# A change to a kernel

A Trainium2 kernel in raw Bass. Each change is traced through the code before it is run; then its result is given, and at the end why.

## The inputs

From the reference program:

~~~python
D_MODEL = 2048
BATCH = 1
SEQ = 1024
DEPTH = 1
D_MIX = D_MODEL
D_HGRN = D_MIX // 2
D_GLA = D_MIX - D_HGRN
HGRN_DK = 128
HGRN_HEADS = D_HGRN // HGRN_DK
HGRN_DV = D_HGRN // HGRN_HEADS
GLA_HEADS = 4
GLA_DK_TOTAL = D_GLA // 2
GLA_DK = GLA_DK_TOTAL // GLA_HEADS
GLA_DV = D_GLA // GLA_HEADS
GLA_GATE_RANK = 16
GLA_GATE_TAU = 16.0
PLE_DIM = 256
CHUNK = 64
EPS = 1e-6
IN_SPLITS = [D_HGRN, D_HGRN, D_HGRN, D_HGRN,
             GLA_DK_TOTAL, GLA_DK_TOTAL, D_GLA, D_GLA,
             GLA_GATE_RANK]
D_IN = sum(IN_SPLITS)
kernel_name = "hgrn2_gla_parallel_heads_ple"
_drawn_inputs = setup_inputs
def setup_inputs(seed: int = 0) -> dict:
    key = jax.random.key(seed)
    ks = jax.random.split(key, 16)
    f32 = jnp.float32
    nrm = lambda k, shape, s: (jax.random.normal(k, shape, f32) * s)
    gain = lambda k, shape: 1.0 + 0.02 * jax.random.normal(k, shape, f32)
    return {
        "x": jax.random.normal(ks[0], (BATCH, SEQ, D_MODEL), f32),
        "p": jax.random.normal(ks[1], (DEPTH, BATCH, SEQ, PLE_DIM), f32),
        "norm_mix_w": gain(ks[2], (DEPTH, D_MODEL)),
        "w_in": nrm(ks[3], (DEPTH, D_MODEL, D_IN), D_MODEL ** -0.5),
        "hgrn_lb": nrm(ks[4], (DEPTH + 1, D_HGRN), 0.1),
        "gla_gate_w2": nrm(ks[5], (DEPTH, GLA_GATE_RANK, GLA_DK_TOTAL), GLA_GATE_RANK ** -0.5),
        "gla_gate_b": nrm(ks[6], (DEPTH, GLA_DK_TOTAL), 0.01),
        "hgrn_norm_w": gain(ks[7], (DEPTH, D_HGRN)),
        "gla_norm_w": gain(ks[8], (DEPTH, D_GLA)),
        "w_out": nrm(ks[9], (DEPTH, D_MIX, D_MODEL), D_MIX ** -0.5),
        "ple_proj": nrm(ks[10], (DEPTH, PLE_DIM, D_MODEL), PLE_DIM ** -0.5),
        "ple_norm_w": gain(ks[11], (DEPTH, D_MODEL)),
        "ple_gate_norm_w": gain(ks[12], (DEPTH, D_MODEL)),
        "ple_gate_w": nrm(ks[13], (DEPTH, D_MODEL, D_MODEL), D_MODEL ** -0.5),
        "ple_gate_b": nrm(ks[14], (DEPTH, D_MODEL), 0.01),
        "final_norm_w": gain(ks[15], (D_MODEL,)),
    }
def setup_inputs(seed=0):
    import zlib
    import numpy as np
    out = dict(_drawn_inputs(seed))
    spreads = {}
    factors = {'norm_mix_w': 3.28,
     'hgrn_lb': 8.0,
     'gla_gate_b': 30.002,
     'hgrn_norm_w': 86.989,
     'gla_norm_w': 91.462,
     'ple_norm_w': 200.0,
     'ple_gate_norm_w': 64.0,
     'ple_gate_b': 200.0,
     'final_norm_w': 20.712}
    for name, (base, spread) in spreads.items():
        noise = np.random.default_rng([zlib.crc32(name.encode()), seed]).standard_normal(out[name].shape)
        drawn = base * np.exp(spread * noise) if base else spread * noise
        out[name] = __import__('jax').numpy.asarray(drawn.astype(out[name].dtype))
    for name, factor in factors.items():
        out[name] = (out[name] * factor).astype(out[name].dtype)
    return out
~~~

## The kernel

This version passes the check below. Parts that the changes do not touch are left out, as marked.

~~~python
from contextlib import ExitStack
import numpy as np
import concourse.bass as bass
from concourse import mybir
F32 = mybir.dt.float32
F32R = mybir.dt.float32r
U8 = mybir.dt.uint8
ALU = mybir.AluOpType
ACT = mybir.ActivationFunctionType
AX = mybir.AxisListType
P = 128
SEQ, D = 1024, 2048
KT = D // P
HALVES = 2
TH = SEQ // HALVES
C = 128
NC_ = TH // C
LEVELS = 7
NH, NG = 8, 4
HEADS = NH + NG
PLE = 256
RANK = 16
EPS = 1e-6
# ... lines 24 to 27 left out
TOKEN_TILES = 6
SLABS_H, SLABS_G = 4, 6
I_SLABS = NH * SLABS_H + NG * SLABS_G
E_SLABS, E_TILES = 2, HALVES * KT
OUT_SLABS = 28
GATE_SLABS = OUT_SLABS
# ... lines 34 to 37 left out
S_OUT = E_SLABS + HALVES * I_SLABS
S_GATE = S_OUT + OUT_SLABS
HK = KT // 2
# ... lines 41 to 55 left out
G_TILES = [gate_tile(n, j) + (n, j) for n in range(GATE_SLABS) for j in range(2) if gate_tile(n, j)]
G_NO = {(n, j): q for q, (h, c, n, j) in enumerate(G_TILES)}
TOKEN_FIRST = HK
def part_done(n, j=1):
    return tile_done(t_of(S_OUT)) + 2 * n + j
def gate_done(n, j=1):
    return part_done(OUT_SLABS + n, j)
# ... lines 63 to 70 left out
        return (HK if a in (22, 20) else 0) + k
# ... lines 72 to 78 left out
def slab_columns():
# ... lines 80 to 84 left out
    cols = []
# ... lines 86 to 93 left out
class Steps:
    def __init__(self, eng, sem, spacer):
        self.eng, self.sem, self.n, self.spacer = eng, sem, 0, spacer
    def mark(self, ins):
        ins.then_inc(self.sem, 1)
        self.n += 1
    def wait(self):
        if self.n:
            self.eng.wait_ge(self.sem, self.n)
# ... lines 103 to 111 left out
def build(nc, x_feat, p, slabs, w_glr, w2, vec, lb_rows, masks, restart, ident_d, out, e_scratch, y_scratch, w_sums, t_sums, h_kept, h_signed, e_ready):
    with ExitStack() as ctx:
# ... lines 114 to 117 left out
        act_hi = sb("act_hi", [P, KT, TH], F32R)
        act_lo = sb("act_lo", [P, KT, TH], F32R)
        feat = sb("feat", [P, KT, TH])
        w_hi = [sb(f"w_hi{i}", [P, 2, 1024], F32R) for i in range(2)]
        w_lo = [sb(f"w_lo{i}", [P, 2, 1024], F32R) for i in range(2)]
        w_raw = [sb(f"w_raw{j}", [P, 1024]) for j in range(2)]
        work = sb("work", [P, 22, TH])
# ... lines 125 to 138 left out
        ident = sb("ident", [P, P])
        ones = sb("ones", [P, P])
# ... lines 141 to 171 left out
        mask_f32 = work[:, 17:21, :].rearrange("p n t -> p (n t)")[:, 0:LEVELS * TH // 2]
        glr_raw = work[:, 17:21, :].rearrange("p n t -> p (n t)")[:, 4 * TH - KT * RANK:]
# ... lines 174 to 179 left out
        r_h = [glr_t, state_h[:, 0:TH]]
        f_r = [glr_t]
        e_in = [unit(16), unit(19), unit(18)]
        e_back = [unit(20), unit(21), unit(18), r_e0[:, :]]
        t_in = [restart_sb[:, :], glr_t, unit(16), unit(19)] + [feat[:, 4 + u, :] for u in range(4)]
        gate_t = [state_g[:, TH:2 * TH], x_lv2[:, :], state_h[:, TH:2 * TH]]
        sq = [unit(17), unit(21)]
        h_in = [glr_r[:, :].bitcast(F32), None, unit(20)]
        def tile(h, c):
            return (feat if h == 0 else work)[:, bass.ds(c, 1), :].rearrange("p o n -> p (o n)")
        def gate_at(h, c):
            return ((feat, work)[h] if h == c // HK else (work, feat)[h])[:, c if h == c // HK else (c + HK) % KT, :]
# ... lines 192 to 194 left out
        h_in[1] = glr_all[:, 0:TH].bitcast(F32)
        early = [e_in, [unit(17), unit(20), unit(21)]]
# ... lines 197 to 200 left out
        g_vec = vecs[:, 32 + 3 * HEADS:32 + 3 * HEADS + 3 * KT]
# ... lines 202 to 209 left out
        o_ss, o_var, o_r, o_tmp = small[:, 36:40], small[:, 40:44], small[:, 44:48], small[:, 48:52]
        def bank(name):
            return ctx.enter_context(nc.psum_tensor(name, [P, 512], F32))
        acc = [bank("acc0"), bank("acc1")]
        lv_ps = [bank("lv0"), bank("lv1")]
        so_ps = [bank("so0"), bank("so1")]
# ... lines 216 to 229 stand in the diff
        ROWS_X, ROWS_E, ROWS_H, ROWS_F = (1, 2), (3, 4), (5, 6), (7, 8)
        rows_ps = {1: lv_ps[0], 2: lv_ps[1], 3: so_ps[0], 4: so_ps[1], 5: lv_ps[0], 6: lv_ps[1], 7: so_ps[1]}
        const_loaded, glrw_loaded = sem("const_loaded"), sem("glrw_loaded")
        const_ready = sem("const_ready")
        lb_arg, lb_exp = sem("lb_arg"), sem("lb_exp")
        first_loaded = sem("first_loaded")
# ... lines 236 to 239 left out
        w_hi_ready, w_lo_ready = sem("w_hi_ready"), sem("w_lo_ready")
        act_hi_ready, act_lo_ready = sem("act_hi_ready"), sem("act_lo_ready")
# ... lines 242 to 250 left out
        acc_ready = sem("acc_ready")
# ... lines 252 to 283 left out
        rows_ready, rvar_ready, ry0_ready = sem("rows_ready"), sem("rvar_ready"), sem("ry0_ready")
# ... lines 285 to 287 left out
        f_scaled, out_stored = sem("f_scaled"), sem("out_stored")
        tok_ready, tok_factor, tok_scaled = sem("tok_ready"), sem("tok_factor"), sem("tok_scaled")
        diag_ready, fbc_ready = sem("diag_ready"), sem("fbc_ready")
        cols_hi, cols_lo = sem("cols_hi"), sem("cols_lo")
        z_arg, z_sig = sem("z_arg"), sem("z_sig")
        z_sum, z_sq, z_var, z_y0 = sem("z_sum"), sem("z_sq"), sem("z_var"), sem("z_y0")
# ... lines 294 to 314 left out
        LATE_SCALES = range(8, KT)
# ... lines 316 to 322 left out
        out_banks = [acc[0], acc[1], tr_ps, ms_ps]
        out_free = [acc_free[0], acc_free[1], sem("tr_free"), sem("ms_free")]
# ... lines 325 to 332 left out
        def gate_place(n, j):
            return n % 2 * 2 + j
        def gate_turn(n):
            base = 10 if gate_place(n, 0) else OUT_PAIR + WIDE + 10
            return base + n // 2
        def gate_freed(n):
            return tile_free(gate_turn(n))
# ... lines 340 to 346 left out
        def fill_no(a, k):
            return FILL_NO[a] + k + 1
# ... lines 349 to 375 left out
        def _(sp):
            W_OUT = E_SLABS + I_SLABS
# ... lines 378 to 547 left out
            sp.wait_ge(act_lo_ready, fill_no(14, HK - 1))
            for n in range(GATE_SLABS):
# ... lines 550 to 555 left out
                if 1 <= n <= 4:
                    for k in (2 * n - 2, 2 * n - 1):
                        sp.wait_ge(t2_made, k + 1)
                        sp.dma_start(t_sums[7, k], work[:, HK + k, :]).then_inc(t2_stored, 16)
                if n - 1 in EARLY_AT:
                    store_early(n - 1)
                if n + 1 < GATE_SLABS:
# ... lines 563 to 573 left out
                        load_tile(G_NO[n + 1, j])
                if n == 4:
                    sp.wait_ge(copied, 2 * HK * 64)
                    sp.wait_ge(summed, 2 * HK * 64)
                if n + 3 < GATE_SLABS:
                    load_slab(S_GATE + n + 3)
# ... lines 580 to 597 stand in the diff
                              (ls_ready, 1), (o_copied, 1), (y_ready, 1), (masked, 2), (y_stored, 16),
                              (e_added, 1)):
                pool.sem_inc(s, credit)
            for k in range(0, KT, 2):
                pool.wait_ge(x_loaded[k // 4], 16)
                if k >= 8:
                    pool.wait_ge(x_added, k - 7)
                nc.gpsimd.tensor_tensor(x_sq[k % 8], feat[:, k, :], feat[:, k, :], ALU.mult).then_inc(x_even, 1)
# ... lines 606 to 608 left out
            def add_to(dst, src):
                return g.dma_start(dst, src, accum_op=ALU.add, max_dma_last_dim=4096)
            W_OUT = E_SLABS + I_SLABS
            def weight_sums(u, c):
                row, u0, no = W_OUT + u * KT, 4 * u, u * HK + c
                a11, a12, a21, a22 = slabs[row + c, 0], slabs[row + c, 1], slabs[row + HK + c, 0], slabs[row + HK + c, 1]
                s1, s2, s3, s4 = (w_sums[u0 + i, c] for i in range(4))
# ... lines 616 to 636 left out
            T1, T2, T3, T4 = (t_sums[u] for u in range(4))
            for c in range(0, HK, 2):
                pool.wait_ge(y_stored, (HEADS + c + 1) * 16 + 32)
                b11, b12n = flat(y_scratch[0], c, 2), flat(y_scratch[1], c, 2)
                g.dma_start(flat(T1, c, 2), b11).then_inc(t_copied, 16)
                g.dma_start(flat(T3, c, 2), b12n).then_inc(t_copied, 16)
                pool.wait_ge(t_copied, c * 16 + 32)
                add_to(flat(T1, c, 2), b12n).then_inc(t_summed, 16)
# ... lines 645 to 647 left out
            for c in range(0, HK, 2):
                g.dma_start(flat(T2, c, 2), flat(T1, c, 2)).then_inc(t_copied, 16)
            n_copied += HK // 2 * 16
            pool.wait_ge(t_copied, n_copied)
            def load_t(a, k):
                src = {10: T1, 11: T2, 12: T3, 13: T4, 14: y_scratch[1, HK:KT]}[a]
                u = t_place(a, k)
                if a > 10:
                    pool.wait_ge(act_lo_ready, FILL_NO[a] + k + 1 - T_BUFS + (2 if a == 11 and k < 2 else 0))
# ... lines 657 to 714 left out
        def _(pe):
            def passes(ps, lhs_hi, lhs_lo, rhs_hi, rhs_lo, start, stop):
                nc.tensor.matmul(ps, lhs_lo, rhs_hi, start=start, stop=False)
                nc.tensor.matmul(ps, lhs_hi, rhs_lo, start=False, stop=False)
                return nc.tensor.matmul(ps, lhs_hi, rhs_hi, start=False, stop=stop)
            def slab(g, par, pair, hooks=None, fill=None, frees=False, turned=False):
                hooks = hooks or {}
                pe.wait_ge(acc_free[par], pair + 1)
                for step in range(KT):
# ... lines 724 to 730 left out
                    cols = slice((k % 8) * P, (k % 8 + 1) * P)
# ... lines 732 to 786 left out
            def state_update(R, nb, h):
                pe.wait_ge(ktpos_ready, R + 1)
                pe.wait_ge(o_copied, R + 1)
                for c in range(NC_ - h):
                    last = nc.tensor.matmul(so_view(nb, c), kt_pos[:, c * P:(c + 1) * P],
                                            v_pos[:, c * nb * P:(c + 1) * nb * P], start=True, stop=True)
                last.then_inc(su_ready, 1)
            def level(R, l):
# ... lines 795 to 797 left out
                for c in range(2):
                    queries = x_lv[l % 3][:, 2 * C:4 * C].rearrange("p (b n) -> p b n", b=2)
                    scores = lv_ps[l % 2][:, 0:2 * C].rearrange("p (b n) -> p b n", b=2)
                    last = nc.tensor.matmul(scores[:, :, c * half:(c + 1) * half], x_lv[l % 3][:, c * C:(c + 1) * C],
                                            queries[:, :, c * half:(c + 1) * half], start=True, stop=True)
                last.then_inc(lv_ready, 1)
            def readout(R, nb, h):
# ... lines 805 to 807 left out
                for c in range(NC_):
                    nc.tensor.matmul(so_view(nb, c), attn[:, c * C:(c + 1) * C],
                                     v_pos[:, c * nb * P:(c + 1) * nb * P], start=True, stop=h == 0 and c == 0)
                    if h or c:
                        last = nc.tensor.matmul(so_view(nb, c), qb[:, c * C:(c + 1) * C],
                                                s_in_t[:, c * nb * P:(c + 1) * nb * P], start=False, stop=True)
                last.then_inc(o_ready, 1)
            def o_transpose(R, nb, logit_no=None, glr_half=None):
# ... lines 816 to 820 left out
                for vb in range(nb):
                    for c in range(NC_):
                        last = nc.tensor.transpose((tr_ps, ms_ps)[vb][:, c * P:(c + 1) * P],
# ... lines 824 to 832 left out
            def glr_product(h):
# ... lines 834 to 836 left out
                for k in range(KT):
                    nc.tensor.matmul(ms_ps[:, :], glr_all[:, k * 2 * RANK:k * 2 * RANK + P], act_lo[:, k, :], start=(k == 0), stop=False)
                    last = nc.tensor.matmul(ms_ps[:, :], glr_all[:, k * 2 * RANK:k * 2 * RANK + P], act_hi[:, k, :], start=False, stop=(k == KT - 1))
# ... lines 840 to 851 left out
            def hgrn_iteration(h, n, rec_nb, first=False):
                r0 = h * HEADS + n
                R = r0 - 1
                hooks = [{}, {}, {}, {}]
                if rec_nb:
                    rec_h = 0 if first else h
                    hooks = rec_hooks(R, rec_nb, rec_h) + [{1: lambda: readout(R, rec_nb, rec_h)}]
# ... lines 859 to 864 left out
                for j in range(SLABS_H):
                    slab(n * SLABS_H + (s_in(h) + j), j % 2, n * 2 + (pair + j // 2), hooks[j],
                         fill=h if first and j == 0 else None)
            def gla_iteration(h, m, rec_nb, frees=False):
                r0 = h * HEADS + (m + NH)
                R = r0 - 1
                hooks = rec_hooks(R, rec_nb, h) + [
# ... lines 872 to 877 left out
                for j in range(SLABS_G):
                    slab(m * SLABS_G + (s_in(h) + NH * SLABS_H + j), j % 2, m * 3 + (pair + j // 2), hooks[j],
                         frees=frees and j == SLABS_G - 1, turned=frees and h == 1 and j == SLABS_G - 1)
            pe.wait_ge(const_ready, 1)
            for _ in range(20):
                nc.tensor.matmul(tr_ps[:, 0:P], ones[:, :], ones[:, :], start=True, stop=True)
            for t in range(E_TILES):
                es, e, h = t // KT, t % KT // 2, t % 2
                pe.wait_ge(acc_free[h], t // 2 + 1)
                cols = slice(e * P, (e + 1) * P)
                for k in range(2):
# ... lines 889 to 891 left out
                    elif t % KT == 0 or (t == 4 and k == 1):
                        pe.wait_ge(w_hi_ready, es * 2 + (k + 1))
                        pe.wait_ge(w_lo_ready, es * 2 + (k + 3))
# ... lines 895 to 898 left out
                    last = passes(acc[h][:, :], w_hi[es][:, k, cols], w_lo[es][:, k, cols],
                                  act_hi[:, a, :], act_lo[:, a, :], k == 0, k == 1)
                last.then_inc(acc_ready, 1)
# ... lines 902 to 914 left out
            out_hooks = {n: last_head[n] for n in range(6)}
            out_hooks[20] = {2: lambda: row_sums(ROWS_E[0], e_added, KT + 1, e_sum[0])}
            out_hooks[26] = {2: lambda: row_sums(ROWS_H[0], h_added, 24, h_sum[0])}
            out_hooks[24] = {2: lambda: row_sums(ROWS_E[1], e_added, 2 * KT + 1, e_sum[1])}
            for n in range(OUT_SLABS):
                out_parts(n, out_hooks.get(n, {}))
            def gate_parts(n, hooks):
# ... lines 922 to 986 stand in the diff
            A = nc.scalar.activation
            act.preload_act_table_set("natural_log_exp_and_others")
            def split_weights(g, par, js=(0, 1)):
                if not isinstance(g, int):
                    act.wait_ge(acc_ready, tile_done(t_of(g - 2)))
                elif g >= 4:
                    act.wait_ge(acc_ready, slab_done(g - 2))
                elif g >= 2:
                    act.wait_ge(acc_ready, tile_done((g - 2) * KT + KT - 1))
                for j in js:
                    act.wait_ge(raw_loaded[j], g * 16 + 16)
                    nc.scalar.copy(w_hi[par][:, j, :], w_raw[j][:, :]).then_inc(w_hi_ready, 1)
            def softplus(no, src, ready_sem, ready_val, bias=None):
                act.wait_ge(ready_sem, ready_val)
                act.wait_ge(ls_ready, no + 1)
                st.mark(A(t1, src, ACT.Abs) if bias is None else A(t1, src, ACT.Abs, bias=bias))
                st.wait()
                st.mark(A(t1, t1, ACT.Exp, scale=-1.0))
                st.wait()
                A(t1, t1, ACT.Ln, bias=1.0).then_inc(sp_ready, 1)
            def sigmoid(no):
                act.wait_ge(ls_ready, no + 2)
                A(t2, t2, ACT.Exp).then_inc(sig_ready, 1)
            def row_rsqrt(no, dst, tmp):
                act.wait_ge(rvar_ready, no)
                st.mark(A(tmp, rows_ps[no][:, :], ACT.Ln))
                st.wait()
                A(dst, tmp, ACT.Exp, scale=-0.5).then_inc(ry0_ready, 1)
            def fill_high(a, k):
                if a == 0:
                    if k == E_SPLIT:
                        act.wait_ge(acc_ready, tile_done(E_TILES - 1))
                    act.wait_ge(xn_ready, k + 1)
                elif a in GROUPS:
                    if k == 0:
                        act.wait_ge(acc_ready, part_done(4 * (a - 9) - 1))
                    act.wait_ge(t_in_loaded[t_place(a, k)], t_turn(a, k) * 16 + 16)
                elif a in GATE_GROUPS:
                    if k == 0:
                        act.wait_ge(acc_ready, gate_done({21: 3, 22: 7, 23: 11, 20: 15, 24: 19}[a]))
# ... lines 1027 to 1031 left out
                elif a == 4:
                    act.wait_ge(hs_ready, (k if k < HK else HK + k) + 1)
                    if k < HK:
                        act.wait_ge(acc_ready, part_done(OUT_SLABS - 5))
                    else:
                        if k < KT - 2:
                            act.wait_ge(act_free, 14 + ((k - HK) // 2 + 1))
                        else:
                            act.wait_ge(acc_ready, part_done(OUT_SLABS - 1))
                else:
                    if k < KT - 2:
                        act.wait_ge(act_free, {1: 0, 2: 7}[a] + (k // 2 + 1))
                    else:
                        act.wait_ge(acc_ready, slab_done({1: s_in(1), 2: S_OUT}[a] - 1))
# ... lines 1046 to 1049 left out
                place, src, scale = act_place(a, k), fill_src(a, k), fill_scale(a, k)
# ... lines 1051 to 1073 left out
            def v_copy(R, nb):
                act.wait_ge(vtr_ready, R + 1)
                v = v_pos[:, 0:NC_ * nb * P].rearrange("p (c b n) -> p c b n", b=nb, n=P)
                for vb in range(nb):
                    ins = nc.scalar.copy(v[:, :, vb, :], (tr_ps, ms_ps)[vb][:, :].rearrange("p (c n) -> p c n", n=P))
# ... lines 1079 to 1084 left out
            def o_squares(R, nb):
                act.wait_ge(o_copied, R + 2)
                for c in range(NC_):
                    ins = A(junk[:, c * nb * P:(c + 1) * nb * P], on_pos[:, c * nb * P:(c + 1) * nb * P],
# ... lines 1089 to 1356 left out
            def part_copy(n, j):
                c = 2 * GATE_PARTS[n][1] + j
                act.wait_ge(acc_ready, gate_done(n, j))
                at = gate_place(n, j)
                act.wait_ge(*tile_stored(KT + c))
                act.wait_ge(act_lo_ready, fill_no(4, HK + c))
                dst = feat[:, HK + c, :]
                nc.scalar.copy(dst, out_banks[at][:, :]).then_inc(out_free[at], 1)
            def g_sigmoid(q):
                h, c = G_TILES[q][0:2]
                act.wait_ge(logit_at, q + 1)
                A(gate_at(h, c), gate_at(h, c), ACT.Sigmoid, bias=g_vec[:, 3 * c:3 * c + 1]).then_inc(sig_ready, 1)
            def g_square(q):
# ... lines 1370 to 1378 left out
                A(sq[q % 2], gate_at(h, c), ACT.Square).then_inc(g2_sq, 1)
                if h == 1 and TOKEN_FIRST <= c < TOKEN_FIRST + N_TOK:
                    A(gate_at(h, c), gate_at(h, c), ACT.Copy, scale=g_vec[:, 3 * c + 2:3 * c + 3]).then_inc(fw_ready, 1)
            for n in range(GATE_SLABS):
                before = [G_NO[n - 1, j] for j in range(2)] if (n - 1, 0) in G_NO else []
                if n + 1 < GATE_SLABS and n:
# ... lines 1385 to 1387 left out
                if n + 1 < GATE_SLABS and n:
# ... lines 1389 to 1394 left out
                if n in (2, 22):
                    act.preload_act_table_set("natural_log_exp_and_others")
                    if n == 2:
                        row_rsqrt(ROWS_H[1], r_h[1], h_sum[1])
                    else:
                        row_rsqrt(ROWS_F[0], f_r[0], g_sum[0])
# ... lines 1401 to 1404 left out
                    for j in range(2):
                        part_copy(n, j)
                if (n, 0) in G_NO and n < GATE_SLABS - 1:
                    g_sigmoid(G_NO[n, 0])
                if before:
                    g_square(before[0])
# ... lines 1411 to 1452 stand in the diff
            st = Steps(vec_e, vec_steps, lambda: v.memset(vec_dummy[:, :], 0.0))
            def newton(r, y0, var, tmp):
                st.mark(v.tensor_tensor(tmp, y0, y0, ALU.mult))
                st.wait()
                st.mark(v.tensor_tensor(tmp, tmp, var, ALU.mult))
                st.wait()
                st.mark(v.tensor_scalar(tmp, tmp, -0.5, 1.5, ALU.mult, ALU.add))
                st.wait()
                return v.tensor_tensor(r, y0, tmp, ALU.mult)
            def low_weights(g, par, js=(0, 1)):
                for j in js:
                    vec_e.wait_ge(w_hi_ready, g * 2 + (j + 1))
                    v.tensor_tensor(w_lo[par][:, j, :], w_raw[j][:, :], w_hi[par][:, j, :].bitcast(F32),
                                    ALU.subtract).then_inc(w_lo_ready, 1)
            def row_factors(no, dst, total):
                vec_e.wait_ge(rows_ready, no)
                v.tensor_scalar(rows_ps[no][:, :], rows_ps[no][:, :], 1.0 / D, EPS, ALU.mult, ALU.add).then_inc(rvar_ready, 1)
                vec_e.wait_ge(ry0_ready, no)
                st.mark(newton(dst, dst, rows_ps[no][:, :], total))
                st.wait()
            def fill_low(a, k):
                vec_e.wait_ge(act_hi_ready, fill_no(a, k))
                place, src, scale = act_place(a, k), fill_src(a, k), fill_scale(a, k)
                if scale is None:
                    v.tensor_tensor(act_lo[:, place, :], src, act_hi[:, place, :].bitcast(F32), ALU.subtract
                                    ).then_inc(act_lo_ready, 1)
                else:
                    v.scalar_tensor_tensor(out=act_lo[:, place, :], in0=src, scalar=scale,
                                           in1=act_hi[:, place, :].bitcast(F32), op0=ALU.mult, op1=ALU.subtract
                                           ).then_inc(act_lo_ready, 1)
            def x_add(no, src):
                vec_e.wait_ge(x_squared, no + (1 - KT // 2))
                v.tensor_tensor(sq_sum[:, :], sq_sum[:, :], src, ALU.add).then_inc(x_added, 1)
                vec_e.wait_ge(x_added, no + 1)
            def x_scale(k, r):
                x = feat[:, bass.ds(k, 1), :].rearrange("p o n -> p (o n)")
                v.tensor_tensor(x, x, r, ALU.mult).then_inc(xn_ready, 1)
            def log_sigmoid(no, src):
                vec_e.wait_ge(sp_ready, no + 1)
                st.wait()
                v.scalar_tensor_tensor(out=t2, in0=src, scalar=0.0, in1=t1, op0=ALU.min, op1=ALU.subtract
                                       ).then_inc(ls_ready, 1)
            def silu(sig, dst, src, scale, par):
                vec_e.wait_ge(sig_ready, sig + 1)
                v.scalar_tensor_tensor(out=dst, in0=src, scalar=scale, in1=t2, op0=ALU.mult, op1=ALU.mult
                                       ).then_inc(acc_free[par], 1)
            def rec_begin(R):
                st.wait()
                v.tensor_tensor(kt.rearrange("p (b c n) -> p b c n", b=2, n=C), chunk_last(b_t, C),
                                b_t.rearrange("p (b c n) -> p b c n", b=2, n=C), ALU.subtract).then_inc(kt_arg, 1)
# ... lines 1503 to 1527 left out
            def state_chain(R, nb, state, h):
# ... lines 1529 to 1533 left out
                for c in range(NC_ - h):
# ... lines 1535 to 1537 left out
                    if h or c:
                        ins = v.scalar_tensor_tensor(out=dst, in0=s_in_t[:, c * w:(c + 1) * w], scalar=e_last[:, c:c + 1],
                                                     in1=ps, op0=ALU.mult, op1=ALU.add)
                    else:
                        ins = v.tensor_copy(dst, ps)
                    st.mark(ins) if c < NC_ - 1 - h else ins.then_inc(s_ready, 1)
            def o_copy(R, nb):
# ... lines 1545 to 1548 left out
                for c in range(NC_):
                    ps = so_ps[(c * nb) // NC_][:, (c * nb) % NC_ * P:((c * nb) % NC_ + nb) * P]
                    ins = v.scalar_tensor_tensor(out=on_pos[:, c * w:(c + 1) * w], in0=v_pos[:, c * w:(c + 1) * w],
                                                 scalar=diag[:, c:c + 1], in1=ps, op0=ALU.mult, op1=ALU.add)
                    st.mark(ins) if c < NC_ - 1 else ins.then_inc(o_copied, 1)
            def o_norm(R, nb):
# ... lines 1555 to 1560 left out
                for c in range(NC_):
                    ins = v.tensor_scalar(on_pos[:, c * w:(c + 1) * w], on_pos[:, c * w:(c + 1) * w],
                                          o_r[:, c:c + 1], None, ALU.mult)
                    st.mark(ins) if c < NC_ - 1 else ins.then_inc(on_ready, 1)
            def y_out(R, nb):
                norm_col = 2 if nb == 1 else 1
                vec_e.wait_ge(ontr_ready, R + 1)
                for vb in range(nb):
                    ins = v.scalar_tensor_tensor(out=y_tiles[:, vb * TH:(vb + 1) * TH], in0=(tr_ps, ms_ps)[vb][:, :],
# ... lines 1570 to 1933 left out
            def g_part(n, j):
                what, i = GATE_PARTS[n]
                c = 2 * i + j
                at = gate_place(n, j)
# ... lines 1938 to 1991 left out
            def g_sum_up(q):
                h, c = G_TILES[q][0:2]
                vec_e.wait_ge(sig_ready, SIG_GATE + q + 1)
                st.wait()
                if q in BY_DMA:
                    v.tensor_tensor(gate_at(h, c), e_in[q % 3], gate_at(h, c), ALU.mult).then_inc(g2_sum, 1)
                    return
                st.mark(v.tensor_tensor(e_in[q % 3], e_in[q % 3], gate_at(h, c), ALU.mult))
                st.wait()
                v.tensor_tensor(gate_at(h, c), h_in[q % 3], e_in[q % 3], ALU.add).then_inc(g2_sum, 1)
            def g_add(q):
                h = G_TILES[q][0]
                vec_e.wait_ge(g2_sq, q + 1)
                v.tensor_tensor(g_sum[h], g_sum[h], sq[q % 2], ALU.add).then_inc(g2_ready, 1)
                vec_e.wait_ge(g2_ready, q + 1)
            def f_scale(n):
                v.scalar_tensor_tensor(out=gate_at(0, n), in0=gate_at(0, n), scalar=g_vec[:, 3 * n + 2:3 * n + 3], in1=f_r[0],
                                       op0=ALU.mult, op1=ALU.mult).then_inc(f_scaled, 1)
            LAST = len(G_TILES) - 1
            for n in range(GATE_SLABS):
                before = [G_NO[n - 1, j] for j in range(2)] if (n - 1, 0) in G_NO else []
                if n + 1 < GATE_SLABS and n:
# ... lines 2014 to 2016 left out
                if n + 1 < GATE_SLABS and n:
# ... lines 2018 to 2020 left out
                if n == 2:
                    row_factors(ROWS_H[1], r_h[1], h_sum[1])
                    st.mark(v.memset(g_sum[1], 0.0))
                    st.wait()
                elif n == 22:
                    row_factors(ROWS_F[0], f_r[0], g_sum[0])
# ... lines 2027 to 2031 left out
                if n < GATE_SLABS - 1:
# ... lines 2033 to 2041 left out
                    for u in SCALES_AT.get(n, ()):
                        f_scale(u)
                    g_part(n, 1)
                    if (n, 1) in G_NO:
                        g_logits(n, 1)
                        g_embed(G_NO[n, 1])
# ... lines 2048 to 2113 stand in the diff
    for l in range(LEVELS):
        s = 1 << l
        u = np.arange(C // 2)[None, :]
        same = j // (2 * s) == u // s
        out[:, l, 0, :, :] = (same & (j % (2 * s) < s))[:, None, :]
        out[:, l, 1, :, :] = (same & (j % (2 * s) >= s))[:, None, :]
    return out.reshape(C, LEVELS * 2 * C)
def kernel(**inputs):
# ... lines 2122 to 2138 left out
    g_vec = np.stack([by_tile(a["ple_gate_b"][0]), by_tile(a["ple_norm_w"][0]), by_tile(a["final_norm_w"])], axis=2)
    vec = np.concatenate([by_tile(a["norm_mix_w"][0]), by_tile(a["ple_gate_norm_w"][0]),
                          head_vec.reshape(P, -1), g_vec.reshape(P, -1), np.zeros((P, KT), np.float32)], axis=1)
    restart = np.ones((P, TH), np.float32)
    restart[:, 0:2 * C:C] = 0.0
    restart[:, 3 * C - 1::C] = 0.0
    x_kept = in_positions(a["x"].reshape(HALVES, TH, D))
    arrays = {
# ... lines 2147 to 2155 left out
        "ident": np.eye(P, dtype=np.float32),
# ... lines 2157 to 2164 left out
    t_sums = nc.dram_tensor("t_sums", (8, KT // 2, P, TH), F32, kind="Internal").ap()
# ... lines 2166 to 2171 left out
    by_token = made[1, TOKEN_FIRST:TOKEN_FIRST + TOKEN_TILES]
    made[1, TOKEN_FIRST:TOKEN_FIRST + TOKEN_TILES] = by_token.reshape(TOKEN_TILES, P, NC_, P).transpose(0, 3, 2, 1).reshape(TOKEN_TILES, P, TH)
    return in_positions(made.transpose(0, 3, 1, 2).reshape(HALVES, TH, D)).reshape(1, SEQ, D)
~~~

## The check

Each version is built for the chip and then run in the instruction-level simulator with its race detector on. The run must end, and the outputs must be finite and agree with the reference within bounds. A version can fail by a data race, a semaphore race, a deadlock, NaN or inf, wrong values, a read of memory that it has not written, or a refusal by the build. The simulator fills memory that was never written with NaN and refuses most reads of bytes that still belong to an earlier tile.

## Change 1, to the kernel above

~~~diff
--- before.py
+++ after.py
@@ -216,14 +216,11 @@
         tr_ps, ms_ps = bank("tr"), bank("ms")
         N_TOK = TOKEN_TILES
         f_var, f_tok, f_tmp = small[:, 40:44], small[:, 44:48], small[:, 48:52]
-        PART = TH // 2
         z_g, z_2, z_1 = [x_lv2[:, :], state_h[:, TH:2 * TH]], [r_e0[:, :], state_g[:, TH:2 * TH]], [unit(17), unit(21)]
-        z_ps = [[tr_ps[:, 0:PART], ms_ps[:, 0:PART]], [acc[0][:, 0:PART], acc[1][:, 0:PART]]]
-        z_rows = [[so_ps[u][:, part:part + 1] for u in range(2)] for part in range(2)]
+        z_ps = [tr_ps[:, :], ms_ps[:, :]]
+        z_rows = [t[:, 0:1] for t in lv_ps + so_ps]
         f_diag = sq_sum[:, :]
         Z_ORDER = list(range(TOKEN_FIRST + N_TOK, KT)) + list(range(TOKEN_FIRST))
-        def tokens(part):
-            return slice(part * PART, (part + 1) * PART)
         def tok_block(c):
             pair = (tr_ps, acc[0])[c // 2][:, c % 2 * 2 * P:(c % 2 + 1) * 2 * P]
             return (lv_ps + so_ps)[c][:, :], pair
@@ -580,18 +577,16 @@
             for u in LATE_SCALES:
                 store_out(0, u)
             T0, T1 = TOKEN_FIRST, TOKEN_FIRST + N_TOK
-            for part in range(2):
-                for u in range(0, KT - N_TOK, 2):
-                    n = Z_ORDER[u]
-                    sp.wait_ge(f_scaled, KT + part * (KT - N_TOK) + (u + 2))
-                    at = work[:, n:n + 2, tokens(part)] if n >= HK else feat[:, HK + n:HK + n + 2, tokens(part)]
-                    sp.dma_start(out[1, n:n + 2, :, tokens(part)].rearrange("k p n -> p k n"), at
-                                 ).then_inc(out_stored, 16)
-                for u, (n0, n1) in enumerate(((T0, T0 + 4), (T0 + 4, T1))):
-                    sp.wait_ge(tok_scaled, part * NC_ + 2 * u + 2)
-                    sp.dma_start(out[1, n0:n1, :, tokens(part)].rearrange("k p n -> p k n"), work[:, n0:n1, tokens(part)]
-                                 ).then_inc(out_stored, 16)
-            sp.wait_ge(out_stored, (KT + 2 * (2 + (KT - N_TOK) // 2)) * 16)
+            for u in range(0, KT - N_TOK, 2):
+                n = Z_ORDER[u]
+                sp.wait_ge(f_scaled, KT + (u + 2))
+                at = work[:, n:n + 2, :] if n >= HK else feat[:, HK + n:HK + n + 2, :]
+                sp.dma_start(out[1, n:n + 2].rearrange("k p n -> p k n"), at).then_inc(out_stored, 16)
+                if u in (2, 6):
+                    n0, n1 = ((T0, T0 + 4), (T0 + 4, T1))[u // 4]
+                    sp.wait_ge(tok_scaled, (u // 4 + 1) * NC_)
+                    sp.dma_start(out[1, n0:n1].rearrange("k p n -> p k n"), work[:, n0:n1, :]).then_inc(out_stored, 16)
+            sp.wait_ge(out_stored, (KT + 2 + (KT - N_TOK) // 2) * 16)
         @block.gpsimd
         def _(pool):
             for s, credit in ((w_lo_ready, 2), (acc_ready, 2), (acc_free[0], 1), (acc_free[1], 1), (out_free[2], 1), (out_free[3], 1),
@@ -922,65 +917,52 @@
                 g, par, what = S_GATE + n, n % 2, GATE_PARTS[n][0]
                 place = HK if what in (P2, P7, P5) else 0
                 fill = {0: (4, 0), 4: (4, HK), 8: (21, 0), 12: (22, 0), 16: (23, 0), 20: (20, 0), 24: (24, 0)}.get(n)
-                for part in (range(2) if n == GATE_SLABS - 1 else (None,)):
-                    for j in range(2):
-                        at = gate_place(n, j)
-                        if part == 1:
-                            pe.wait_ge(out_free[j], gate_freed(n - 1))
-                        else:
-                            pe.wait_ge(out_free[at], gate_turn(n) + 1)
-                        pe.wait_ge(w_hi_ready, g * 2 + (j + 1))
-                        pe.wait_ge(w_lo_ready, g * 2 + (j + 3))
-                        to, toks = (out_banks[at][:, :], slice(0, TH)) if part is None else (z_ps[part][j], tokens(part))
-                        for k in range(HK):
-                            if fill is not None and j == 0:
-                                pe.wait_ge(act_hi_ready, fill_no(fill[0], fill[1] + k))
-                                pe.wait_ge(act_lo_ready, fill_no(fill[0], fill[1] + k))
-                            cols = slice(k * P, (k + 1) * P)
-                            last = passes(to, w_hi[par][:, j, cols], w_lo[par][:, j, cols],
-                                          act_hi[:, place + k, toks], act_lo[:, place + k, toks],
-                                          k == 0, k == HK - 1)
-                            if k == HK - 1:
-                                last.then_inc(acc_ready, 1)
-                            if j * HK + k in hooks and part != 0:
-                                hooks[j * HK + k]()
-            def row_products(part):
+                for j in range(2):
+                    at = gate_place(n, j)
+                    pe.wait_ge(out_free[at], gate_turn(n) + 1)
+                    pe.wait_ge(w_hi_ready, g * 2 + (j + 1))
+                    pe.wait_ge(w_lo_ready, g * 2 + (j + 3))
+                    for k in range(HK):
+                        if fill is not None and j == 0:
+                            pe.wait_ge(act_hi_ready, fill_no(fill[0], fill[1] + k))
+                            pe.wait_ge(act_lo_ready, fill_no(fill[0], fill[1] + k))
+                        cols = slice(k * P, (k + 1) * P)
+                        last = passes(out_banks[at][:, :], w_hi[par][:, j, cols], w_lo[par][:, j, cols],
+                                      act_hi[:, place + k, :], act_lo[:, place + k, :], k == 0, k == HK - 1)
+                        if k == HK - 1:
+                            last.then_inc(acc_ready, 1)
+                        if j * HK + k in hooks:
+                            hooks[j * HK + k]()
+            def row_products():
                 def blocks(sq_tile, start=False, stop=False):
-                    for u in range(2):
-                        toks = slice((2 * part + u) * C, (2 * part + u + 1) * C)
-                        last = nc.tensor.matmul(z_rows[part][u], sq_tile[:, toks], ones[:, 0:1], start=start, stop=stop)
+                    for c in range(NC_):
+                        last = nc.tensor.matmul(z_rows[c], sq_tile[:, c * C:(c + 1) * C], ones[:, 0:1], start=start, stop=stop)
                     return last
                 pe.wait_ge(g2_ready, 2 * KT - 2)
                 blocks(g_sum[1], start=True)
-                pe.wait_ge(z_sq, 2 * part + 1)
+                pe.wait_ge(z_sq, 1)
                 blocks(z_1[0])
-                pe.wait_ge(z_sq, 2 * part + 2)
+                pe.wait_ge(z_sq, 2)
                 blocks(z_1[1], stop=True).then_inc(rows_ready, 1)
             gate_hooks = {1: {4: lambda: row_sums(ROWS_H[1], h_added, 2 * KT, h_sum[1])},
                           21: {10: lambda: row_sums(ROWS_F[0], g2_ready, KT, g_sum[0])}}
             for n in range(GATE_SLABS):
                 gate_parts(n, gate_hooks.get(n, {}))
-            def by_token(part):
+            def by_token():
                 pe.wait_ge(fw_ready, N_TOK)
-                pe.wait_ge(z_arg, 2 * part + 2)
-                for c in range(2 * part, 2 * part + 2):
-                    for n in range(N_TOK):
-                        to = tok_block(c)[n // 4][:, n % 4 * P:(n % 4 + 1) * P]
-                        last = nc.tensor.transpose(to, gate_at(1, TOKEN_FIRST + n)[:, c * C:(c + 1) * C], ident[:, :])
-                last.then_inc(tok_ready, 1)
-            def factors(part):
-                pe.wait_ge(diag_ready, part + 1)
-                pe.wait_ge(z_arg, 2 * part + 2)
                 for u in range(2):
-                    c = 2 * part + u
-                    last = nc.tensor.matmul(z_ps[part][1][:, u * C:(u + 1) * C], ones[:, :], f_diag[:, c * C:(c + 1) * C], start=True, stop=True)
-                last.then_inc(fbc_ready, 1)
-            row_products(0)
-            factors(0)
-            row_products(1)
-            by_token(0)
-            factors(1)
-            by_token(1)
+                    for c in range(NC_):
+                        for n in range(4 * u, (4, N_TOK)[u]):
+                            to = tok_block(c)[n // 4][:, n % 4 * P:(n % 4 + 1) * P]
+                            last = nc.tensor.transpose(to, gate_at(1, TOKEN_FIRST + n)[:, c * C:(c + 1) * C], ident[:, :])
+                        last.then_inc(tok_ready, 1)
+            def factors():
+                pe.wait_ge(diag_ready, 1)
+                pe.wait_ge(z_arg, 2)
+                nc.tensor.matmul(z_ps[1], ones[:, :], f_diag, start=True, stop=True).then_inc(fbc_ready, 1)
+            row_products()
+            factors()
+            by_token()
         @block.scalar
         def _(act):
             st = Steps(act, act_steps, lambda: nc.scalar.copy(act_dummy[:, :], vecs[:, 0:1]))
@@ -1411,42 +1393,34 @@
                 if n == GATE_SLABS - 1:
                     g_square(before[1])
                 st.fresh()
-            def z_sigmoid(part, j):
+            def z_sigmoid(j):
                 bias = g_vec[:, 3 * (HK - 2 + j):3 * (HK - 2 + j) + 1]
-                act.wait_ge(z_arg, 2 * part + j + 1)
-                A(z_2[j][:, tokens(part)], z_g[j][:, tokens(part)], ACT.Sigmoid, bias=bias).then_inc(z_sig, 1)
-            def z_square(part, j):
-                act.wait_ge(z_sum, 2 * part + j + 1)
+                act.wait_ge(z_arg, j + 1)
+                A(z_2[j], z_g[j], ACT.Sigmoid, bias=bias).then_inc(z_sig, 1)
+            def z_square(j):
+                act.wait_ge(z_sum, j + 1)
                 act.wait_ge(g2_ready, 2 * KT - 2)
-                A(z_1[j][:, tokens(part)], gate_at(1, HK - 2 + j)[:, tokens(part)], ACT.Square).then_inc(z_sq, 1)
-            def z_rsqrt(part):
-                cols = slice(2 * part, 2 * part + 2)
-                act.wait_ge(z_var, part + 1)
-                st.mark(A(f_tmp[:, cols], f_var[:, cols], ACT.Ln))
-                st.wait()
-                A(f_tok[:, cols], f_tmp[:, cols], ACT.Exp, scale=-0.5).then_inc(z_y0, 1)
-            def z_token(part, u):
+                A(z_1[j], gate_at(1, HK - 2 + j), ACT.Square).then_inc(z_sq, 1)
+            def z_rsqrt():
+                act.wait_ge(z_var, 1)
+                st.mark(A(f_tmp, f_var, ACT.Ln))
+                st.wait()
+                A(f_tok, f_tmp, ACT.Exp, scale=-0.5).then_inc(z_y0, 1)
+            def z_token(u):
                 n0, n1 = ((TOKEN_FIRST, TOKEN_FIRST + 4), (TOKEN_FIRST + 4, TOKEN_FIRST + N_TOK))[u]
-                act.wait_ge(tok_ready, part + 1)
-                act.wait_ge(tok_factor, part + 1)
-                for c in range(2 * part, 2 * part + 2):
+                act.wait_ge(tok_factor, 1)
+                for c in range(NC_):
+                    act.wait_ge(tok_ready, u * NC_ + (c | u) + 1)
                     A(work[:, n0:n1, c * C:(c + 1) * C], tok_block(c)[u].rearrange("p (k n) -> p k n", n=C), ACT.Copy,
                       scale=f_tok[:, c:c + 1]).then_inc(tok_scaled, 1)
-            z_sigmoid(0, 0)
-            z_sigmoid(0, 1)
-            z_square(0, 0)
-            z_square(0, 1)
-            z_sigmoid(1, 0)
-            z_sigmoid(1, 1)
+            z_sigmoid(0)
+            z_square(0)
+            z_sigmoid(1)
             act.preload_act_table_set("natural_log_exp_and_others")
-            z_rsqrt(0)
-            z_square(1, 0)
-            z_square(1, 1)
-            z_rsqrt(1)
-            z_token(0, 0)
-            z_token(0, 1)
-            z_token(1, 0)
-            z_token(1, 1)
+            z_square(1)
+            z_rsqrt()
+            z_token(0)
+            z_token(1)
         @block.vector
         def _(vec_e):
             v = nc.vector
@@ -2048,66 +2022,57 @@
                     if before and (n, 0) not in G_NO:
                         g_add(before[0])
                     st.fresh()
-            def z_product(part, j):
+            def z_product(j):
                 c = HK - 2 + j
-                x = feat[:, HK + c, tokens(part)]
-                vec_e.wait_ge(acc_ready, gate_done(GATE_SLABS - 1, 0) + 2 * part + j)
+                x = feat[:, HK + c, :]
+                vec_e.wait_ge(acc_ready, gate_done(GATE_SLABS - 1, j))
                 vec_e.wait_ge(out_free[gate_place(GATE_SLABS - 5, j)], gate_freed(GATE_SLABS - 5))
-                st.mark(v.tensor_tensor(x, x, z_ps[part][j], ALU.add))
-                st.wait()
-                v.tensor_tensor(z_g[j][:, tokens(part)], x, r_h[1][:, tokens(part)], ALU.mult).then_inc(z_arg, 1)
-            def z_gate(part, j):
-                c, q, cols = HK - 2 + j, LAST - 1 + j, tokens(part)
-                vec_e.wait_ge(z_sig, 2 * part + j + 1)
-                st.mark(v.tensor_tensor(z_2[j][:, cols], e_in[q % 3][:, cols], z_2[j][:, cols], ALU.mult))
-                st.wait()
-                v.tensor_tensor(gate_at(1, c)[:, cols], h_in[q % 3][:, cols], z_2[j][:, cols], ALU.add).then_inc(z_sum, 1)
-            def z_variance(part):
-                lo = 2 * part
-                vec_e.wait_ge(rows_ready, ROWS_F[1] + part)
-                st.mark(v.tensor_scalar(f_var[:, lo:lo + 1], z_rows[part][0], 1.0 / D, EPS, ALU.mult, ALU.add))
-                v.tensor_scalar(f_var[:, lo + 1:lo + 2], z_rows[part][1], 1.0 / D, EPS, ALU.mult, ALU.add).then_inc(z_var, 1)
-            def z_factor(part):
-                lo = slice(2 * part, 2 * part + 2)
-                vec_e.wait_ge(z_y0, part + 1)
-                newton(f_tok[:, lo], f_tok[:, lo], f_var[:, lo], f_tmp[:, lo]).then_inc(tok_factor, 1)
-                vec_e.wait_ge(tok_factor, part + 1)
-                st.mark(v.tensor_scalar(f_diag[:, 2 * part * C:(2 * part + 1) * C], ident[:, :], f_tok[:, 2 * part:2 * part + 1],
-                                        None, ALU.mult))
-                v.tensor_scalar(f_diag[:, (2 * part + 1) * C:(2 * part + 2) * C], ident[:, :], f_tok[:, 2 * part + 1:2 * part + 2],
-                                None, ALU.mult).then_inc(diag_ready, 1)
-            def z_scale(part, u0, u1):
-                vec_e.wait_ge(fbc_ready, part + 1)
-                vec_e.wait_ge(z_sum, 2 * part + 2)
-                for n in Z_ORDER[u0:u1]:
-                    t = gate_at(1, n)[:, tokens(part)]
-                    v.scalar_tensor_tensor(out=t, in0=t, scalar=g_vec[:, 3 * n + 2:3 * n + 3], in1=z_ps[part][1],
+                st.mark(v.tensor_tensor(x, x, z_ps[j], ALU.add))
+                st.wait()
+                v.tensor_tensor(z_g[j], x, r_h[1], ALU.mult).then_inc(z_arg, 1)
+            def z_gate(j):
+                c, q = HK - 2 + j, LAST - 1 + j
+                vec_e.wait_ge(z_sig, j + 1)
+                st.wait()
+                st.mark(v.tensor_tensor(z_2[j], e_in[q % 3], z_2[j], ALU.mult))
+                st.wait()
+                v.tensor_tensor(gate_at(1, c), h_in[q % 3], z_2[j], ALU.add).then_inc(z_sum, 1)
+            def z_variance():
+                vec_e.wait_ge(rows_ready, ROWS_F[1])
+                for c in range(NC_):
+                    ins = v.tensor_scalar(f_var[:, c:c + 1], z_rows[c], 1.0 / D, EPS, ALU.mult, ALU.add)
+                    ins.then_inc(z_var, 1) if c == NC_ - 1 else st.mark(ins)
+            def z_factor():
+                vec_e.wait_ge(z_y0, 1)
+                newton(f_tok, f_tok, f_var, f_tmp).then_inc(tok_factor, 1)
+                vec_e.wait_ge(tok_factor, 1)
+                for c in range(NC_):
+                    ins = v.tensor_scalar(f_diag[:, c * C:(c + 1) * C], ident[:, :], f_tok[:, c:c + 1], None, ALU.mult)
+                    ins.then_inc(diag_ready, 1) if c == NC_ - 1 else st.mark(ins)
+            def z_scale():
+                vec_e.wait_ge(fbc_ready, 1)
+                vec_e.wait_ge(z_sum, 2)
+                for n in Z_ORDER[0:KT - N_TOK]:
+                    t = gate_at(1, n)
+                    v.scalar_tensor_tensor(out=t, in0=t, scalar=g_vec[:, 3 * n + 2:3 * n + 3], in1=z_ps[1],
                                            op0=ALU.mult, op1=ALU.mult).then_inc(f_scaled, 1)
-            z_product(0, 0)
-            z_product(0, 1)
+            z_product(0)
             g_embed(LAST - 1)
             g_add(LAST - 3)
             g_add(LAST - 2)
-            st.wait()
-            z_gate(0, 0)
+            z_gate(0)
             g_embed(LAST)
-            st.wait()
-            z_gate(0, 1)
-            z_product(1, 0)
-            z_product(1, 1)
             for u in LATE_SCALES[0:2]:
                 f_scale(u)
-            z_variance(0)
-            z_factor(0)
-            z_gate(1, 0)
-            z_gate(1, 1)
-            for u in LATE_SCALES[2:]:
+            z_product(1)
+            for u in LATE_SCALES[2:3]:
                 f_scale(u)
-            z_scale(0, 0, 4)
-            z_variance(1)
-            z_factor(1)
-            z_scale(0, 4, KT - N_TOK)
-            z_scale(1, 0, KT - N_TOK)
+            z_gate(1)
+            for u in LATE_SCALES[3:]:
+                f_scale(u)
+            z_variance()
+            z_factor()
+            z_scale()
 def level_masks():
     j = np.arange(C)[:, None]
     out = np.zeros((C, LEVELS, 2, 2, C // 2), np.float32)
~~~

### Trace

1. The hunks in order.
- Setup: `PART` and `tokens` go; `z_ps` becomes whole `tr_ps`, `ms_ps`; `z_rows` becomes column 0 of lv0, lv1, so0, so1.
- sp: five full-width pair stores of half 1, with two token stores at u = 2 and 6; final `out_stored` wait changes.
- PE: the last slab is no longer split; `row_products`, `by_token`, `factors` cover all four chunks; the wait `out_free[j], gate_freed(n - 1)` goes; `tok_ready` counts 8.
- ACT: `z_sigmoid`, `z_square`, `z_rsqrt`, `z_token` become full width, in a new order.
- DVE: `z_product` through `z_scale` become full width, in a new order; `st.wait()` moves into `z_gate`.

2. Last slab, n = 27. `gate_place(27, j)` = 1*2+j, so tiles go to `out_banks[2]` = `tr_ps` and `out_banks[3]` = `ms_ps`, which is exactly `z_ps[j]`. PE waits `out_free[at], gate_turn(n) + 1` as part 0 did. `acc_ready` rises twice; `z_product(j)` waits `gate_done(27, j)`, so the last wait equals the last count. Output is 512 fp32, one 2 KiB bank. While DVE reads `tr_ps` in `z_product(0)`, PE writes `ms_ps`: different banks.

3. Does anything still need the removed wait on acc banks? Slab 26 used acc[0] and acc[1] (places 0 and 1). Only `by_token` now rewrites acc[0], for c = 2, 3. It follows `factors`, which waits `diag_ready`. That comes after every DVE `g_part`, and after `z_y0`, which ACT posts after all its loop copies. The Trainium skill states DVE and ACT queues are strict FIFO, and the unchanged kernel signals only the last of a run of DVE writes to other engines (`o_copied`). Whichever engine read slab 26, the read is behind `diag_ready`. Closed.

4. `row_products`. It waits `g2_ready` 30. LAST is 31, and `g_add(28)`, `g_add(29)` bring the count to 30. Then c = 0..3 write [128,1] into lv0, lv1, so0, so1 with start=True. Are old rows still being read there? Row 7 is `so_ps[1]`, used at n = 22; row 6 is `lv_ps[1]`, used at n = 2; row 4 is `so_ps[0]`. Their DVE and ACT uses all precede `g2_ready` 30. Each chunk has a bank of its own, so one group's start cannot clear another's bits, which the Trainium skill's PSUM page warns of for one bank and quadrant. Three contributions follow: `g_sum[1]`, `z_1[0]`, `z_1[1]`, so all 16 tiles are counted. `rows_ready` goes from 7 to 8, matching `ROWS_F[1]`.

5. Progress of ACT against DVE. ACT: sigmoid(0) needs `z_arg` 1, from `z_product(0)`, the first DVE tail call. DVE then runs `g_embed(30)`, `g_add(28)` and `g_add(29)`; `g_square` of these q values is already issued in the ACT loop at n = 27. `z_gate(0)` needs `z_sig` 1. ACT square(0) needs `z_sum` 1 and `g2_ready` 30, both reached without another ACT item. DVE `z_product(1)` gives `z_arg` 2, ACT sigmoid(1) gives `z_sig` 2, `z_gate(1)` gives `z_sum` 2, square(1) gives `z_sq` 2. PE then posts `rows_ready` 8, DVE `z_var` 1, ACT `z_y0` 1, DVE `diag_ready` 1, PE `fbc_ready` 1. No cycle.

6. Buffers in that chain. z_1 is units 17 and 21, the same as `sq`. Could square(0) overwrite unit 17 before `g_add(28)` reads it, or square(1) unit 21 before `g_add(29)`? `act.wait_ge(g2_ready, 2 * KT - 2)` closes both. `z_g[0]` is x_lv2, formerly also written at this point in its first columns; `z_g[1]` and `z_2[1]` are now written later than before. DVE itself writes `z_g`; ACT writes `z_2[1]` only after `z_arg` 2, behind all loop logits. The body of `g_embed` is left out, so its sources cannot be listed.

7. `z_gate(1)` reads `e_in[31 % 3]` = unit 19 made by `g_embed(31)`. Two `f_scale`, `z_product(1)` and one `f_scale` lie between. The opening `st.wait()` in `z_gate` takes over the deleted outer wait and covers all marks. `z_gate` writes `gate_at(1, 6 + j)`: with h = 1 and c//8 = 0 this is feat[14 + j], the `x` of `z_product`. The `z_sig` wait descends from the `z_arg` posted by the instruction that read x. Ordered.

8. Variance and factor. `f_var` columns 0..3: three marked writes, the fourth posts `z_var`; ACT Ln and Exp are separated by `st.wait()`. `newton` starts after `z_y0`, which descends from `z_var`, so every column is visible. Then `wait_ge(tok_factor, 1)` precedes the diag writes. `f_diag` is `sq_sum`; if `g_sum[1]` shares it, the PE reads are over at `rows_ready`. Four 128-column blocks fill 512 columns, and the one matmul with `ones` gives each token's factor in `ms_ps`. Its last reader, `z_product(1)`, is closed by `z_arg` 2.

9. `by_token`. u = 0: c = 0..3, n = 0..3 fills bank c (lv0, lv1, so0, so1), count 1..4. Does this overwrite `z_rows` before DVE reads them? `factors` waited `diag_ready`, later than `z_variance`. u = 1: n = 4, 5 go to `tr_ps` columns 0:256 and 256:512 for c = 0, 1, and to acc[0] for c = 2, 3, counts 5..8. Could ACT read `tr_ps` for c = 0 while PE writes c = 1 in the same bank? The wait is `u * NC_ + (c | u) + 1`: c = 0 gives 4 + 1 + 1 = 6, c = 1 gives 6, c = 2 and 3 give 8. Both writes of a shared bank are done first. For u = 0 the waits are 1, 2, 3, 4, one bank each. DVE meanwhile reads `ms_ps`, which neither PE nor ACT touches.

10. Source overlap. `gate_at(1, 8 + n)` is work[8 + n]. `z_token(0)`, chunk c, rewrites work[8:12] at chunk c after PE read that chunk; u = 1 reads work[12] and work[13] only. `z_token(1)` rewrites these after counts 6 and 8. `fw_ready` 6 precedes all transposes. Output shapes are [128, 4, 128] and [128, 2, 128], matching the 512 and 256 source columns. Each entry is token by feature within chunk, as the host's `reshape(TOKEN_TILES, P, NC_, P)` expects.

11. `z_scale` takes Z_ORDER[0:10] = 14, 15, 0..7, with one PSUM input. `z_sum` 2 covers 6 and 7. `f_scaled` reaches 16 + 10; the late scales split 2, 1, 5, which is all eight. sp at u = 0 waits 18 and stores work[14:16]; u = 2 waits 20 and stores feat[8:10], then waits `tok_scaled` 4 for work[8:12]; u = 6 waits 24, then 8 for work[12:14]; u = 8 waits 26 and stores feat[14:16]. That is 5 + 2 stores plus 16 of half 0, 23 in all, equal to `KT + 2 + 5`. All 16 tiles of half 1 are stored once.

12. No fault was found. The riskiest access is the ACT read of the shared `tr_ps` and acc[0] banks beside PE transposes, closed by `(c | u)`; next is reuse of acc[0] without its own wait, closed through `diag_ready`. What remains is the unseen body of `g_embed`. The forecast is that the version passes.

Verdict before the run: it passes the check (chance of passing: 90 in 100).

### Result

The version passed the check. It also gave the right result on a Trainium2 chip.

## Why change 1 passed

A near version failed with a data race:

~~~text
PsumBankConflict: PSUM bank conflict (core 0): Activation READ(tr) and the earlier PE WRITE(tr) both use PSUM bank 6, partitions 0-31, and nothing orders them: the earlier instruction is PE instruction #9438 and engine Activation is only synchronized with PE instructions through #9436.
Prior Instruction I-9708 :  PE Matmult out=[dt.float32@tr_set+384:[[512, 128], [1, 128]]] in=[dt.float32@ident_set:[[128, 128], [1, 128]], dt.float32@work_set+6784:[[11264, 128], [1, 128]]] start_tensor_calc=True stop_tensor_calc=True is_transpose=True tile_size=(128, 128) tile_position=(0, 0)  update:S[tok_ready]++1
[cut]
~~~

From that version to this one:

~~~diff
--- before.py
+++ after.py
@@ -1411,5 +1411,5 @@
                 act.wait_ge(tok_factor, 1)
                 for c in range(NC_):
-                    act.wait_ge(tok_ready, u * NC_ + c + 1)
+                    act.wait_ge(tok_ready, u * NC_ + (c | u) + 1)
                     A(work[:, n0:n1, c * C:(c + 1) * C], tok_block(c)[u].rearrange("p (k n) -> p k n", n=C), ACT.Copy,
                       scale=f_tok[:, c:c + 1]).then_inc(tok_scaled, 1)
~~~

The place most likely to break is the ACT read in `z_token(1)`. `tok_block(c)` puts chunks 0 and 1 in one bank, columns 0:256 and 256:512 of `tr_ps`, and chunks 2 and 3 in acc[0]. PE signals `tok_ready` after every chunk, so counts 5 and 6 belong to `tr_ps`, and 7 and 8 to acc[0].

`act.wait_ge(tok_ready, u * NC_ + (c | u) + 1)` gives 6, 6, 8, 8 for u = 1: both writers of a bank have finished before ACT reads it. For u = 0 it gives 1 to 4, one bank per chunk.

The near version waited `u * NC_ + c + 1`, which is 5 for c = 0. The message names I-9708, PE #9438, a transpose into `tr_set+384`. That is chunk 1, n = 5: 256 + 128. ACT was ordered only through #9436, the last transpose of chunk 0. The columns read and written are disjoint, yet the bank is shared. The rule is in the message ("PSUM bank conflict") and in the Trainium skill's PSUM page: two engines must be kept apart by bank and quadrant, not by address.

The trace in hindsight. The forecast was right. Step 9 decided it: it asked whether ACT could read `tr_ps` while PE writes chunk 1, and recounted 6, 6, 8, 8. Step 4 is false in one detail, "row 4 is `so_ps[0]`": `rows_ps` maps 4 to `so_ps[1]`, and `so_ps[0]` is row 3. Its conclusion stands, since rows 3 and 4 are the early `ROWS_E` sums. Step 6 rested on the unprinted body of `g_embed`, and step 3 partly on unprinted parts of the gate loop; the simulator's pass settles both for the checker, and the chip run gave the right result.

To carry over. When PE transposes for several chunks share a PSUM bank but signal per chunk, compute the reader's wait for each chunk and check that it covers the last PE write to that bank, not just the columns read.
